# A change to a kernel

A Trainium2 kernel in raw Bass. Each change is traced through the code before it is run; then its result is given, and at the end why.

## The inputs

From the reference program:

~~~python
D_MODEL = 1024
BATCH = 1
SEQ = 256
DEPTH = 1
NORM_EPS = 1e-6
N_BRANCHES = 4
BRANCH_WIDTH = 512
D_FF = 4 * D_MODEL
Q_BLOCK = 128
DN_HEADS = 4
DN_HEAD_DIM = 128
DN_CONV = 4
DN_CHUNK = 64
MLA_HEADS = 4
MLA_Q_RANK = 256
MLA_KV_RANK = 128
MLA_NOPE = 128
MLA_ROPE = 64
MLA_V = 128
MLA_QK_DIM = MLA_NOPE + MLA_ROPE
ROPE_THETA = 10000.0
SG_GROUPS = 4
SG_GROUP_DIM = 128
SG_CHUNK = 128
FOX_HEADS = 4
FOX_HEAD_DIM = 128
IN_SPLITS = (
    3 * DN_HEADS * DN_HEAD_DIM,
    DN_HEADS * DN_HEAD_DIM,
    DN_HEADS,
    DN_HEADS,
    MLA_Q_RANK,
    MLA_KV_RANK,
    MLA_ROPE,
    SG_GROUPS * SG_GROUP_DIM,
    SG_GROUPS * SG_GROUP_DIM,
    3 * FOX_HEADS * FOX_HEAD_DIM,
    FOX_HEADS,
    N_BRANCHES * D_MODEL,
)
D_IN = sum(IN_SPLITS)
DEPTH_2 = 2
PLE_DIM = 256
N_EVEN = (DEPTH_2 + 1) // 2
N_ODD = DEPTH_2 // 2
SSD_HEADS = 16
SSD_HEAD_DIM = 64
SSD_INNER = SSD_HEADS * SSD_HEAD_DIM
SSD_GROUPS = 2
SSD_HPG = SSD_HEADS // SSD_GROUPS
SSD_STATE = 128
def setup_inputs(seed=0):
    out = dict(first_inputs(seed))
    for name, value in second_inputs(seed + 1).items():
        if name != "x":
            out[name + "_2"] = value
    return out
def setup_inputs(seed=0):
    import zlib
    import numpy as np
    out = dict(_drawn_inputs(seed))
    spreads = {}
    factors = {'mla_q_norm_g': 5.233,
     'mla_kv_norm_g': 3.37,
     'mla_qk_q_g': 5.053,
     'mla_qk_k_g': 5.242,
     'fox_q_norm_g': 4.035,
     'fox_k_norm_g': 4.323,
     'ssd_conv_b_2': 8.0,
     'ssd_d_2': 47.886,
     'ssd_norm_w_2': 200.0,
     'b_qkv_2': 8.0,
     'attn_sinks_2': 8.0,
     'b_o_2': 5.099,
     'b_ple_gate_2': 8.0,
     'dn_a_log': 32.6,
     'sg_v_norm_g': 3.476,
     'dn_dt_bias': 8.0,
     'dn_out_norm_g': 3.189}
    for name, (base, spread) in spreads.items():
        noise = np.random.default_rng([zlib.crc32(name.encode()), seed]).standard_normal(out[name].shape)
        drawn = base * np.exp(spread * noise) if base else spread * noise
        out[name] = jnp.asarray(drawn.astype(out[name].dtype))
    for name, factor in factors.items():
        out[name] = (out[name] * factor).astype(out[name].dtype)
    return out
~~~

## The kernel

This version passes the check below. Parts that the changes do not touch are left out, as marked.

~~~python
from contextlib import ExitStack
import numpy as np
import concourse.bass as bass
from concourse import mybir
F32 = mybir.dt.float32
F32R = mybir.dt.float32r
I32 = mybir.dt.int32
ACT = mybir.ActivationFunctionType
ALU = mybir.AluOpType
AX_X = mybir.AxisListType.X
P = 128
TOK = 256
NT = TOK // P
D = 1024
# ... lines 15 to 19 left out
W = 512
# ... lines 21 to 27 left out
SSD_H, SSD_D, SSD_N, SSD_G = 16, 64, 128, 2
# ... lines 29 to 41 left out
AHEAD = SPLIT - 1
# ... lines 43 to 90 left out
    for part, k0 in (("a", KD), ("b", 0)):
# ... lines 92 to 125 left out
    plan, at = {}, 0
# ... lines 127 to 156 left out
    at, cols = 0, []
# ... lines 158 to 170 left out
    out, at = {}, 0
# ... lines 172 to 175 left out
def build(nc, a, out):
# ... lines 177 to 183 left out
    with ctx:
# ... lines 185 to 192 left out
        XThi = sb("XThi", [P, KD, TOK], F32R)
        XTlo = sb("XTlo", [P, KD, TOK], F32R)
# ... lines 195 to 210 left out
        def con(name):
            at, n = C[name]
            return ct[:, at:at + n]
        ident = con("ident")
        ones = con("ones")
# ... lines 216 to 294 left out
        dtv = sb("dtv", [P, NT, SSD_H])
        da = sb("da", [P, NT, SSD_H])
        ea2 = sb("ea2", [P, SSD_H])
        acs = sb("acs", [P, 3, SSD_H])
        eac = sb("eac", [P, 2, SSD_H])
# ... lines 300 to 303 left out
        xdt = sb("xdt", [P, NT, D], where=m3a)
# ... lines 305 to 313 left out
        zz = sb("zz", [P, NT, D], where=m3)
        yd = sb("yd", [P, NT, D], where=m3)
        bmt = sb("bmt", [P, 2 * P], where=m3)
        cbm = sb("cbm", [P, 4, P], where=m3)
        em = sb("em", [P, 4, 4, P], where=m3)
        xe = sb("xe", [P, D], where=m3)
        hst = sb("hst", [P, D], where=m3)
        m3b = ExitStack()
        xbcT = sb("xbcT", [P, 12, TOK], where=m3b)
# ... lines 323 to 358 left out
        pm = ctx.enter_context(nc.psum_tensor("pm", [P, 4, BANK], F32))
# ... lines 360 to 367 left out
        S = {n: sem(n) for n in names}
# ... lines 369 to 378 left out
        def begun(name, n):
            return chunks[name][1] + n
# ... lines 381 to 440 left out
        def _(act):
            seq = [0]
            def link(ins):
                seq[0] += 1
                ins.then_inc(S["act_seq"], 1)
                act.wait_ge(S["act_seq"], seq[0])
            def fn(out_, in_, func, **k):
                return nc.scalar.activation(out_, in_, func, **k)
# ... lines 449 to 451 left out
            def high_halves(until):
                while split[0] < min(until, len(units)):
                    u = split[0]
                    w, k, nk, c0, width = units[u]
                    act.wait_ge(s_raw[u % RAW], 16 * arrived[u])
                    if u >= SPLIT:
                        act.wait_ge(S["w_used"], u - SPLIT + 1)
                    fn(whi[:, u % SPLIT, 0:nk, 0:width], raw[:, u % RAW, 0:nk, 0:width],
                       ACT.Copy).then_inc(S["w_hi"], 1)
                    split[0] += 1
# ... lines 462 to 468 left out
            def turn(name, hi, gain=None, first=0, stop=None):
                g0, n, nf = turns[name]
                for g in range(first, n if stop is None else stop):
# ... lines 472 to 474 left out
                    if gain is None:
                        fn(hi[:, 2 * g:2 * g + k, :], bank, ACT.Copy).then_inc(S["t_hi"], 1)
# ... lines 477 to 480 left out
            def turn_tile(name, hi, t):
                g0 = turns[name][0]
                for h in range(2):
# ... lines 484 to 486 left out
                    fn(hi[:, 4 * h:4 * h + 4, t * P:(t + 1) * P], bank, ACT.Copy).then_inc(S["t_hi"], 1)
# ... lines 488 to 504 left out
            fn(colA[:], pm[:, 0, 0:n_a], ACT.Copy)
            fn(colB[:], pm[:, 0, P:P + n_b], ACT.Copy).then_inc(S["cols"], 1)
# ... lines 507 to 527 left out
            fn(abc[:], accT("abc")[:, :, 0:ABC], ACT.Copy).then_inc(evac_at("abc")[0], 1)
# ... lines 529 to 536 left out
            sums = pm[:].rearrange("p a b -> p (a b)")
            link(fn(sums, sums, ACT.Ln, bias=eps6))
            logs()
            fn(sums, sums, ACT.Exp, scale=-0.5).then_inc(S["dn_rn"], 1)
            leave("z", zs[:], ACT.Silu)
            high_halves(begun("fq", 2) + AHEAD)
# ... lines 543 to 547 left out
            for j in range(2):
                fn(by_tile(d_br[diag(j)]), own(2, j), ACT.Copy)
# ... lines 550 to 553 left out
            high_halves(begun("fk", 3) + AHEAD)
            leave("fk", fx[:, :, W:2 * W])
            for s in range(6):
                for hf in range(2):
                    act.wait_ge(S["dn_t1"], 2 * s + hf + 1)
                    cols = slice(hf * TOK, (hf + 1) * TOK)
                    fn((d_t1 if s else d_x)[:, cols], pm[:, 2 * hf, 0:TOK], ACT.Copy).then_inc(S["dn_t1c"], 1)
# ... lines 561 to 565 left out
            fn(d_u, pm[:, 0:2, :].rearrange("p a b -> p (a b)"), ACT.Copy)
            fn(d_w.rearrange("p (k j s) -> p j k s", j=2, s=64), pm[:, 2:4, :].rearrange("p j (k s) -> p j k s", s=64), ACT.Copy).then_inc(S["dn_uws"], 1)
# ... lines 568 to 590 left out
            for t in range(NT):
                fn(abc[:, t, 8:8 + MLA_QR], abc[:, t, 8:8 + MLA_QR], ACT.Copy, scale=rs1[:, 24 + 2 * t:25 + 2 * t])
                last = fn(abc[:, t, 8 + MLA_QR:8 + 3 * P], abc[:, t, 8 + MLA_QR:8 + 3 * P], ACT.Copy,
                          scale=rs1[:, 25 + 2 * t:26 + 2 * t])
            last.then_inc(S["m_cn"], 1)
            high_halves(begun("gate0_0", 2) + AHEAD)
# ... lines 597 to 606 left out
            high_halves(begun("gate0_1", 3) + AHEAD)
# ... lines 608 to 615 left out
            fn(BRhi[:, branch_tiles(2), :].rearrange("p a b -> p (a b)"),
               pm[:, 0:2, :].rearrange("p a b -> p (a b)"), ACT.Copy).then_inc(S["s_hi"], 1)
# ... lines 618 to 624 left out
            for j in range(2):
                ready(f"ukv{j}")
                view = accT(f"ukv{j}").rearrange("p t (h d) -> p t h d", h=2)
                fn(mq[:, 1, :, 2 * j:2 * j + 2, 0:NOPE], view[:, :, :, 0:NOPE], ACT.Copy)
                fn(mv[:].rearrange("p t (h d) -> p t h d", h=4)[:, :, 2 * j:2 * j + 2, :],
                   view[:, :, :, NOPE:NOPE + P], ACT.Copy).then_inc(evac_at(f"ukv{j}")[0], 1)
# ... lines 631 to 633 left out
            for i in range(2):
                act.wait_ge(S["m_ss"], i + 1)
                rstd(rs[:, 8 * i:8 * i + 8], ss[:, 8 * i:8 * i + 8], QK, eps6).then_inc(S["m_rn"], 1)
                if i == 0:
                    squared(1)
                    high_halves(begun("gate2_0", 3) + AHEAD)
            gate(2, 0)
            high_halves(begun("br2_0", 0) + AHEAD)
            act.wait_ge(S["m_tn"], 1)
            fn(mT[:].rearrange("p a b -> p (a b)"), pm[:].rearrange("p a b -> p (a b)"), ACT.Copy)\
# ... lines 644 to 646 left out
            fn(mR[:].rearrange("p a b -> p (a b)"), pm[0:ROPE].rearrange("p a b -> p (a b)"), ACT.Copy)\
                .then_inc(S["m_trc"], 1)
            high_halves(begun("br2_0", 2) + AHEAD)
            act.wait_ge(S["f_t"], 1)
            for i in range(2):
                last = fn(fT[:, 4 * i:4 * i + 4, :].rearrange("p a b -> p (a b)"),
                          pm[:, 2 * i:2 * i + 2, :].rearrange("p a b -> p (a b)"), ACT.Copy,
                          scale=acol(("fox_q_norm_g", "fox_k_norm_g")[i]))
            last.then_inc(S["f_tc"], 1)
            high_halves(begun("br2_1", 1) + AHEAD)
# ... lines 657 to 666 left out
            def probabilities1(st):
                act.wait_ge(S["a_pt"], st + 1)
                fn(pT[:, st % 2], scores(st), ACT.Copy).then_inc(S["a_ptc"], 1)
            def outputs1(st):
                act.wait_ge(S["a_o"], st + 1)
                fn(heads_tiles(BRhi, st), pm[:, 2 * (st % 2), :], ACT.Copy).then_inc(S["a_hi"], 1)
            exponentials1(0)
            high_halves(begun("br2_1", 2) + AHEAD)
# ... lines 675 to 678 left out
            high_halves(begun("gate1_0", 1) + AHEAD)
            outputs1(1)
            high_halves(begun("gate1_0", 2) + AHEAD)
            exponentials1(2)
            high_halves(begun("gate1_0", 3) + AHEAD)
# ... lines 684 to 694 left out
            high_halves(begun("wo0", 1) + AHEAD)
# ... lines 696 to 709 left out
            fn(rb[:], pm[:, 0, 0:TOK], ACT.Copy).then_inc(S["r_rowc"], 1)
            for c in range(DFF // W):
# ... lines 712 to 716 left out
                fn(FFhi[:, 4 * c:4 * c + 4, :], f1s[:], ACT.Copy).then_inc(S["f1_hi"], 1)
# ... lines 718 to 725 left out
            def silu2(j):
                act.wait_ge(*evac_at(f"xbc{j}"))
                fn(xbcT[:, 4 * j:4 * j + 4, :], xbcT[:, 4 * j:4 * j + 4, :], ACT.Silu).then_inc(S["silu2"], 1)
# ... lines 729 to 731 left out
            silu2(1)
            high_halves(landed("dt") + AHEAD)
            logs()
            fn(ea2[:], headv("ssd_a_log"), ACT.Exp)
            act.wait_ge(S["dt_in"], 1)
            fn(sp_y[:], sp_y[:], ACT.Exp, scale=-1.0).then_inc(S["dt_e"], 1)
            high_halves(begun("xbc2", 2) + AHEAD)
            act.wait_ge(S["dt_done"], 1)
            fn(zz[:, :, 0:ZA], accT("dt")[:, :, SSD_H:], ACT.Silu).then_inc(evac_at("dt")[0], 1)
            high_halves(landed("xbc2") + AHEAD)
# ... lines 742 to 752 stand in the diff
            def squares(b):
                act.wait_ge(S["b_yd"], b + 1)
                t, cols = b // 2, slice((b % 2) * W, (b % 2 + 1) * W)
                return fn((xe, hst)[t][:, cols], yd[:, t, cols], ACT.Square, accum_out=ss[:, b:b + 1])
            for hb in range(8):
                act.wait_ge(S["b_e0"], hb + 1)
                row = pm[:, row_bank(hb), :]
                fn(row, row, ACT.Exp).then_inc(S["b_e"], 1)
                if hb == 1:
                    leave("mz1", zz[:, :, ZA + ZB:D], ACT.Silu)
                    logs()
                if hb in (1, 4, 7):
                    high_halves(begun("sc0", (1, 4, 7).index(hb)) + AHEAD)
                if hb in (4, 6):
                    squares(hb // 2 - 2)
# ... lines 768 to 770 left out
            for c in range(2):
# ... lines 772 to 774 left out
                fn(BYhi[:, 8 + 4 * c:12 + 4 * c, :], accF(f"sb{c}"), ACT.Copy).then_inc(S["c_hi"], 1)
# ... lines 776 to 786 left out
            def feed_forward(i):
# ... lines 788 to 797 left out
                for c in range(-(-DFF2 // W)):
# ... lines 799 to 805 left out
                    fn(Hhi[:, 4 * c:4 * c + nf, :], fh[:, 0:nf, :], ACT.Copy).then_inc(S["h_hi"], 1)
# ... lines 807 to 815 left out
                def sigmoid(part, view):
                    act.wait_ge(S["g_x"], 2 * i + part + 1)
# ... lines 818 to 834 left out
            high_halves(begun("aq0", 2) + AHEAD)
# ... lines 836 to 848 left out
            for kv in range(AKV):
                here, there = 64 * (kv % 2), 64 * (1 - kv % 2)
                last = fn(akd[there:there + 64, kv, :], akr[here:here + 64, kv // 2, :], ACT.Copy)
# ... lines 852 to 862 left out
            def probabilities(st):
                act.wait_ge(S["a_pt"], st + 5)
                fn(wPT2[:, st % 2], scores(st), ACT.Copy).then_inc(S["a_ptc"], 1)
            def outputs(st):
                act.wait_ge(S["a_o"], st + 5)
                fn(AThi[:, st, :], pm[:, 2 * (st % 2), 0:TOK], ACT.Copy).then_inc(S["a_hi"], 1)
# ... lines 869 to 883 left out
        def _(v):
            seq = [0]
            V = nc.vector
            def link(ins):
                seq[0] += 1
                ins.then_inc(S["dve_seq"], 1)
                v.wait_ge(S["dve_seq"], seq[0])
# ... lines 891 to 905 left out
            def turn_tile(name, hi, lo, t):
                g0 = turns[name][0]
                for h in range(2):
# ... lines 909 to 911 left out
                    part = slice(4 * h, 4 * h + 4), slice(t * P, (t + 1) * P)
                    V.tensor_tensor(lo[:, part[0], part[1]], bank, hi[:, part[0], part[1]].bitcast(F32),
# ... lines 914 to 916 left out
            def variance(out_, sums, n, eps):
                return V.tensor_scalar(out_, sums, 1.0 / n, eps, ALU.mult, ALU.add)
# ... lines 919 to 922 left out
            def refine_columns(first, n):
                cols = [slice(c, c + 1) for c in range(first, first + n)]
# ... lines 925 to 966 left out
            for t in range(NT):
                last = V.tensor_scalar(ang_0[:, t], con("freq"), posf[:, t:t + 1], None, ALU.mult)
# ... lines 969 to 986 left out
            for j, name in enumerate(("dq", "dk", "dv")):
# ... lines 988 to 999 left out
                if j == 0:
                    v.wait_ge(S["s_wt"], 1)
                    V.tensor_tensor(swT[:], pm[:, 3, :].rearrange("p (g t) -> p g t", g=4),
                                    con("tri").unsqueeze(1).to_broadcast([P, 4, P]), ALU.mult)
# ... lines 1004 to 1032 left out
            sums = pm[:, 0, 0:16].rearrange("p (k h) -> p k h", h=4)
            V.tensor_copy(ncs[:], pm[:, 0, 16:24].rearrange("p (t h) -> p t h", t=NT))
            link(V.tensor_copy(gcs[:, 0:2, :], sums[:, 0:2, :]))
            V.tensor_tensor(gcs[:, 2:4, :], sums[:, 2:4, :], gcs[:, 0:2, :], ALU.subtract).then_inc(S["dn_gcs"], 1)
# ... lines 1037 to 1063 left out
            def level_mask(s):
                V.tensor_tensor(by_tile(d_mls[s % 2]), by_tile(d_lt),
                                con(f"lvl{s}").unsqueeze(1).to_broadcast([P, 8, 64]), ALU.mult).then_inc(S["dn_ml"], 1)
            level_mask(0)
            v.wait_ge(S["dn_ml"], 1)
            V.tensor_tensor(by_tile(d_y), con("identc").unsqueeze(1).to_broadcast([P, 8, 64]), by_tile(d_mls[0]),
# ... lines 1070 to 1074 left out
            for s in range(2, 6):
                for hf in range(2):
                    half = slice(hf * TOK, (hf + 1) * TOK)
                    v.wait_ge(S["dn_pq"], 2 * (s - 2) + hf + 1)
                    V.tensor_tensor(d_x[:, half], d_x[:, half], pm[:, 2 * hf + 1, 0:TOK], ALU.subtract)\
                        .then_inc(S["dn_xn"], 1)
                    V.tensor_tensor(d_y[:, half], d_y[:, half], pm[:, 2 * hf, 0:TOK], ALU.subtract)\
# ... lines 1082 to 1089 left out
            for hf in range(2):
                half = slice(hf * TOK, (hf + 1) * TOK)
                v.wait_ge(S["dn_pq"], 8 + hf + 1)
                V.tensor_tensor(d_y[:, half], d_y[:, half], pm[:, 2 * hf, 0:TOK], ALU.subtract).then_inc(S["dn_y"], 1)
# ... lines 1094 to 1159 left out
            for g in range(4):
                half = pm[:, g // 2, (g % 2) * TOK:(g % 2 + 1) * TOK].rearrange("p (n t) -> p n t", n=NT)
                last = V.scalar_tensor_tensor(out=half, in0=half, scalar=acol("sg_v_norm_g", g),
# ... lines 1163 to 1168 left out
            for h in range(4):
                row = pm[:, 2 + h // 2, (h % 2) * TOK:(h % 2) * TOK + TOK]
                V.scalar_tensor_tensor(out=fD[:, h, 0:P], in0=row[:, 0:P], scalar=ncs[:, 0, h:h + 1],
                                       in1=con("causal0"), op0=ALU.subtract, op1=ALU.add)
# ... lines 1173 to 1284 left out
            def per_head(col):
                return col.unsqueeze(col.ndim).to_broadcast(list(col.shape) + [SSD_D])
            def by_head(ap):
                return ap.rearrange("p (h d) -> p h d", d=SSD_D)
            for j in range(3):
                v.wait_ge(S["w_used"], landed(f"xbc{j}"))
                for back in range(4):
                    for f in range(4 * j, 4 * j + 4):
                        w, x = bcol("ssd_conv_w", 12 * (3 - back) + f), accF(f"xbc{j}")[:, f % 4, 0:TOK - back]
                        if back == 0:
                            last = V.tensor_scalar(xbcT[:, f, :], x, w, bcol("ssd_conv_b", f), ALU.mult, ALU.add)
                        else:
                            last = V.scalar_tensor_tensor(out=xbcT[:, f, back:], in0=x, scalar=w,
                                                          in1=xbcT[:, f, back:], op0=ALU.mult, op1=ALU.add)
# ... lines 1299 to 1301 left out
                if j == 1:
                    turn("p0", PThi, PTlo)
                    v.wait_ge(S["w_used"], landed("dt"))
                    gd = accT("dt")[:, :, 0:SSD_H]
                    link(V.tensor_tensor(gd, gd, headv("ssd_dt_bias").unsqueeze(1).to_broadcast([P, NT, SSD_H]),
# ... lines 1307 to 1311 left out
                    for t in range(NT):
                        V.tensor_tensor(by_head(yd[:, t, :]),
                                        by_head(pm[:, 2 * t:2 * t + 2, :].rearrange("p a b -> p (a b)")),
                                        per_head(headv("ssd_d")), ALU.mult)
                    v.wait_ge(S["dt_e"], 1)
                    softplus = softplus_tail(logit[:], sp_y[:], SSD_H,
                                             acc[:, chunks["dt"][0] % 2, 0, SSD_H + ZA:BANK], 0, 32)
                    V.tensor_copy(dtv[:], softplus)
                    V.scalar_tensor_tensor(out=da[:], in0=softplus, scalar=-1.0,
                                           in1=ea2[:].unsqueeze(1).to_broadcast([P, NT, SSD_H]),
                                           op0=ALU.mult, op1=ALU.mult).then_inc(S["dt_done"], 1)
            v.wait_ge(S["dt_done"], 1)
            for t in range(NT):
# ... lines 1325 to 1338 stand in the diff
            link(V.tensor_tensor(by_head(off), by_head(off), per_head(eac[:, 0, :]), ALU.mult))
            V.tensor_tensor(yd[:, 1, :], off, yd[:, 1, :], ALU.add).then_inc(S["s_yod"], 1)
            def short_input(c):
                v.wait_ge(S["w_used"], landed(f"sh{c}"))
                v.wait_ge(*evac_at(f"sc{c}"))
                gated = accF(f"sh{c}")
                link(V.tensor_tensor(gated, gated, scc[:], ALU.mult))
                for back in range(3):
                    for f in range(4):
                        w = bcol("sc_conv_w", 8 * (2 - back) + 4 * c + f)
                        x = gated[:, f, 0:TOK - back]
# ... lines 1350 to 1367 left out
            def decays(hb):
                c, first = hb // 4, 8 * (hb // 2 % 2) + 4 * (hb % 2)
                v.wait_ge(S["b_row"], hb + 1)
                for r in range(4):
                    row = pm[:, row_bank(hb), r * P:(r + 1) * P]
                    last = V.scalar_tensor_tensor(out=row, in0=row, scalar=acs[:, c, first + r:first + r + 1],
                                                  in1=con("strict"), op0=ALU.subtract, op1=ALU.mult)
                last.then_inc(S["b_e0"], 1)
            def products(hb):
                v.wait_ge(S["b_e"], hb + 1)
                if hb >= 4:
                    v.wait_ge(S["b_y"], hb - 3)
                V.scalar_tensor_tensor(out=em[:, hb % 4], in0=pm[:, row_bank(hb), :].rearrange("p (r s) -> p r s", s=P),
                                       scalar=1.0, in1=cbm[:, hb // 2, :].unsqueeze(1).to_broadcast([P, 4, P]),
                                       op0=ALU.min, op1=ALU.mult).then_inc(S["b_m"], 1)
            def finished(b):
                y = yd[:, b // 2, (b % 2) * W:(b % 2 + 1) * W]
                v.wait_ge(S["b_y"], 2 * b + 2)
                link(V.tensor_tensor(pm[:, 2, :], pm[:, 2, :], y, ALU.add))
                v.wait_ge(*evac_at("dt"))
                for c in range(2):
                    v.wait_ge(*evac_at(f"mz{c}"))
                V.tensor_tensor(y, pm[:, 2, :], zz[:, b // 2, (b % 2) * W:(b % 2 + 1) * W], ALU.mult)\
                    .then_inc(S["b_yd"], 1)
            decays(0)
            decays(1)
            for hb in range(8):
                products(hb)
                if hb < 6:
                    decays(hb + 2)
                if hb % 2:
                    finished(hb // 2)
            short_input(0)
            v.wait_ge(S["y_ss"], 1)
            link(variance(rv[:, 0:4], ss[:, 0:4], W, 1e-5))
            refine_columns(0, 4)
            y4 = yd[:].rearrange("p t (g d) -> p (t g) d", g=2)
            for k in range(4):
                last = V.tensor_scalar(y4[:, k, :], y4[:, k, :], rs[:, k:k + 1], None, ALU.mult)
            last.then_inc(S["y_n"], 1)
            short_output(0)
            short_input(1)
            short_output(1)
            turn("y", BYhi[:, 0:8, :], BYlo[:, 0:8, :], lambda f: bcol("ssd_norm_w", f))
            def staged(turned, t, c):
# ... lines 1413 to 1424 left out
            def normed(n, at, turned, t):
# ... lines 1426 to 1435 left out
                for c in range(2):
                    cols = slice(c * W, (c + 1) * W)
# ... lines 1438 to 1461 left out
            def feed_forward(i):
# ... lines 1463 to 1477 left out
                def gate(part, c, t, whole=True):
                    cols = slice(c * W, (c + 1) * W)
# ... lines 1480 to 1484 left out
                    v.wait_ge(S["g_s"], 2 * i + part + 1)
# ... lines 1486 to 1489 left out
                    v.wait_ge(S["x_end"], 2 * i + part + 1)
                    if whole:
                        V.engine_nop().then_inc(evac_at(name)[0], 1)
                both = slice(0, NT)
# ... lines 1494 to 1499 left out
                else:
                    v.wait_ge(S["t_half"], 5)
                    gate(1, 1, slice(0, 1), False)
                    v.wait_ge(S["w_used"], landed("pg1_1"))
                    gate(2, 1, slice(1, 2))
# ... lines 1505 to 1548 left out
        def _(pe):
            T = nc.tensor
            def turn(name, src, first=0, stop=None):
                g0, n, nf = turns[name]
                for g in range(first, n if stop is None else stop):
                    if g0 + g >= 4:
                        pe.wait_ge(S["t_lo"], g0 + g - 3)
                    for f in range(min(2, nf - 2 * g)):
                        for t in range(NT):
                            k = 2 * g + f
                            last = T.transpose(pm[:, (g0 + g) % 4, f * TOK + t * P:f * TOK + (t + 1) * P],
                                               src[:, t, k * P:(k + 1) * P], ident)
                    last.then_inc(S["t_pe"], 1)
            def turn_tile(name, n, t):
                for h in range(2):
                    g = turns[name][0] + 2 * t + h
                    pe.wait_ge(S["xh"], 4 * n + 2 * t + h + 1)
                    for f in range(4):
                        k = 4 * h + f
                        last = T.transpose(pm[:, g % 4, f * P:(f + 1) * P], X[:, t, k * P:(k + 1) * P], ident)
# ... lines 1569 to 1576 left out
            def unit_T(name, u, hi, lo, t):
                n, first, _, kt, width, _, _ = chunks[name]
                s, tok = u % SPLIT, slice(t * P, (t + 1) * P)
# ... lines 1580 to 1587 left out
            def tiles_apart(name, hi, lo, half, between=None, apart=APART):
# ... lines 1589 to 1591 left out
                for t in range(NT):
# ... lines 1593 to 1598 left out
                    if t == 0 and half:
# ... lines 1600 to 1602 left out
            def product(name, hi, lo, start=0, stop=None, ready=None):
# ... lines 1604 to 1607 left out
                for u in range(first + start, end if stop is None else first + stop):
# ... lines 1609 to 1612 left out
                    for i in range(units[u][2]):
# ... lines 1614 to 1616 left out
                        if mode == "T":
                            for t in range(NT):
                                tok = slice(t * P, (t + 1) * P)
# ... lines 1620 to 1623 left out
                        else:
                            for f in range(width // P):
                                o = acc[:, n % 2, f // 2, (f % 2) * TOK:(f % 2 + 1) * TOK]
                                fs = slice(f * P, (f + 1) * P)
# ... lines 1628 to 1633 left out
            def mm(o, lhs, rhs, start=True, stop=True, **k):
                return T.matmul(o, lhs, rhs, start=start, stop=stop, **k)
# ... lines 1636 to 1638 left out
            T.transpose(pm[:, 3, 0:P], ident, ident).then_inc(S["eye"], 1)
            pe.wait_ge(S["r_in"], 32)
            T.transpose(pm[:, 0, 0:n_a], rowsA[0:n_a, :], ident[0:n_a, 0:n_a])
            T.transpose(pm[:, 0, P:P + n_b], rowsB[0:n_b, :], ident[0:n_b, 0:n_b]).then_inc(S["cols"], 1)
# ... lines 1643 to 1654 left out
            for g in range(4):
                last = T.transpose(pm[:, 3, g * P:(g + 1) * P], sw[:, g, :], ident)
# ... lines 1657 to 1659 left out
            def from_x(name, start=0, stop=None):
                product(name, XThi, XTlo, start, stop)
# ... lines 1662 to 1673 left out
            mm(pm[:, 0, 20:24], con("tri"), nlf[:, 1, :], start=False).then_inc(S["dn_gc"], 1)
# ... lines 1675 to 1697 left out
            for i in range(0, 1024, P):
                T.transpose(flat(i), kT[:, i:i + P], ident)
                last = T.transpose(flat(2 * BANK + i), d_v[:, i:i + P], ident)
            last.then_inc(S["dn_kv"], 1)
            from_x("fk", 3, 4)
            from_x("fv", 0, 1)
            pe.wait_ge(S["dn_vb"], 1)
            pe.wait_ge(S["dn_y1"], 1)
            def blocks(hf, bank, lhs, rhs):
                for k in range(4):
                    for j in range(2):
                        at = slice(hf * TOK + 64 * k, hf * TOK + 64 * k + 64)
                        moving = ident[diag(j), diag(j)] if rhs is None else rhs[diag(j), at]
                        last = mm(pm[diag(j), 2 * hf + bank, 64 * k:64 * k + 64], lhs[diag(j), at], moving)
# ... lines 1712 to 1714 left out
            from_x("fv", 1, 2)
            for s in range(1, 6):
# ... lines 1717 to 1728 left out
                from_x(*(("fv", s + 1, s + 2) if s < 3 else ("sv", s - 3, s - 2)))
            pe.wait_ge(S["dn_y"], 3)
            for i in range(8):
                at, cols = slice(64 * i, 64 * i + 64), slice(P * i, P * i + P)
                for j in range(2):
                    mm(flat(P * i)[diag(j)], d_y[diag(j), at], d_vb[diag(j), cols])
            for i in range(8):
                for j in range(2):
                    last = mm(pm[:, 2 + j, 64 * i:64 * i + 64], d_kbe[diag(j), P * i:P * i + P],
                              d_y[diag(j), 64 * i:64 * i + 64])
            last.then_inc(S["dn_uw"], 1)
            from_x("sv", 3, 4)
            from_x("su", 0, 1)
            for n in range(4):
                t, r = n // 2, 64 * (n % 2)
                rows = slice(r, r + 64)
# ... lines 1745 to 1747 left out
                if n:
                    pe.wait_ge(S["sc_s"], n)
                    for h in range(4):
                        last = mm(pm[rows, 0, h * P:(h + 1) * P], d_w[:, tile(h) + r:tile(h) + r + 64],
                                  d_s[:, h * P:(h + 1) * P])
                    last.then_inc(S["sc_ws"], 1)
                    from_x(*(("su", 2, 3), ("gate0_0", 0, 1), ("gate0_0", 2, 3))[n - 1])
                    for h in range(4):
                        mm(o_bank[:, h * P:(h + 1) * P], qT[:, tile(h) + r:tile(h) + r + 64],
                           d_s[:, h * P:(h + 1) * P], start=h == 0, stop=False, skip_group_check=True)
                pe.wait_ge(S["sc_vn"], n + 1)
                for h in range(4):
                    i = tile(h)
                    last = mm(o_bank[:, h * P:(h + 1) * P], d_at[rows, i // 2:i // 2 + 64], d_vn[rows, i:i + P],
                              start=n == 0 and h == 0, stop=True, skip_group_check=True)
                    if n < 3:
                        last = mm(pm[:, 3, h * P:(h + 1) * P], d_kdec[rows, i:i + P], d_vn[rows, i:i + P])
                last.then_inc(S["sc_su"], 1)
                from_x(*(("su", 1, 2), ("su", 3, 4), ("gate0_0", 1, 2), ("gate0_0", 3, 4))[n])
            from_x("gate0_1", 0, 3)
# ... lines 1768 to 1771 left out
            from_x("gate0_1", 3, 4)
            def half(name, hi, lo, u, i):
                n, first, _, kt, width, mode, _ = chunks[name]
                if u == 0 and i == 0:
                    enter(name)
                if i == 0:
                    pe.wait_ge(S["w_lo"], first + u + 1)
                at, k = (first + u) % SPLIT, UK * u + i
                wh, wl = whi[:, at, i, 0:width], wlo[:, at, i, 0:width]
                if mode == "F":
                    for f in range(width // P):
                        o = acc[:, n % 2, f // 2, (f % 2) * TOK:(f % 2 + 1) * TOK]
                        fs = slice(f * P, (f + 1) * P)
                        T.matmul(o, wh[:, fs], hi[:, k, :], start=k == 0 and f % 2 == 0, stop=False,
                                 skip_group_check=True)
                        T.matmul(o, wh[:, fs], lo[:, k, :], start=False, stop=False, skip_group_check=True)
                        last = T.matmul(o, wl[:, fs], hi[:, k, :], start=False, stop=k == kt - 1,
                                        skip_group_check=True)
                else:
                    for t in range(NT):
                        tok = slice(t * P, (t + 1) * P)
                        o = acc[:, n % 2, t, 0:width]
                        T.matmul(o, hi[:, k, tok], wh, start=k == 0 and name not in CONTINUED, stop=False)
                        T.matmul(o, hi[:, k, tok], wl, start=False, stop=False)
                        last = T.matmul(o, lo[:, k, tok], wh, start=False, stop=k == kt - 1 and name not in PARTIAL)
                if i == 1:
                    last.then_inc(S["w_used"], 1)
# ... lines 1799 to 1801 left out
            def score1(st):
# ... lines 1803 to 1806 left out
                for j in range(2):
                    h = 2 * (st % 2) + j
                    for t in range(NT):
                        o = scores(st)[:, j, P * t:P * t + P * (t + 1)]
                        n = P * (t + 1)
                        if st < 2:
                            mm(o, mT[:, h, t * P:(t + 1) * P], mT[:, 4 + h, 0:n], stop=False)
                            last = mm(o, mR[:, h, t * P:(t + 1) * P], mR[:, 4 + h, 0:n], start=False)
                        else:
                            last = mm(o, fT[:, h, t * P:(t + 1) * P], fT[:, 4 + h, 0:n])
                last.then_inc(S["a_sc"], 1)
            def transposed1(st):
                pe.wait_ge(S["a_p"], st + 1)
                for j in range(2):
                    for k in range(3):
                        last = T.transpose(scores(st)[:, j, k * P:(k + 1) * P],
                                           pS[:, st % 2, j, k * P:(k + 1) * P], ident)
                last.then_inc(S["a_pt"], 1)
            def mixed1(st):
                pe.wait_ge(S["a_ptc"], st + 1)
                for j in range(2):
# ... lines 1828 to 1831 left out
                    mm(o, values[0], pt[:, 0:2 * P], stop=False)
                    last = mm(o[:, P:TOK], values[1], pt[:, 2 * P:3 * P], start=False)
# ... lines 1834 to 1836 left out
            for g in range(4):
                for n in range(NT):
                    last = mm(pm[:, g // 2, (g % 2) * TOK + n * P:(g % 2) * TOK + (n + 1) * P],
# ... lines 1840 to 1842 left out
            for h in range(4):
                row = pm[:, 2 + h // 2, (h % 2) * TOK:(h % 2 + 1) * TOK]
                mm(row, nlf[:, 0, h:h + 1].to_broadcast([P, P]), span("tri", "ones"), stop=False)
                last = mm(row[:, P:TOK], nlf[:, 1, h:h + 1].to_broadcast([P, P]), con("tri"), start=False)
# ... lines 1847 to 1852 left out
            from_x("gate2_0")
            from_x("gate2_1")
            pe.wait_ge(S["m_rope"], 2)
            for i in range(2):
                for h in range(4):
                    for t in range(NT):
                        last = T.transpose(flat((i * 4 + h) * TOK + t * P), mq[:, i, t, h, 0:NOPE], ident)
# ... lines 1860 to 1863 left out
            for i in range(2):
                for h in range(4):
                    for t in range(NT):
                        last = T.transpose(flat((i * 4 + h) * TOK + t * P)[0:ROPE], mq[:, i, t, h, NOPE:QK], ident)
# ... lines 1868 to 1871 left out
            for k in range(8):
                for t in range(NT):
                    last = T.transpose(flat(k * TOK + t * P), fx[:, t, k * P:(k + 1) * P], ident)
# ... lines 1875 to 1880 left out
            half("gate1_0", XThi, XTlo, 0, 0)
            transposed1(0)
            half("gate1_0", XThi, XTlo, 0, 1)
            mixed1(0)
            transposed1(1)
            half("gate1_0", XThi, XTlo, 1, 0)
            mixed1(1)
            half("gate1_0", XThi, XTlo, 1, 1)
            score1(2)
            from_x("gate1_0", 2, 3)
            score1(3)
            from_x("gate1_0", 3, 4)
            half("gate1_1", XThi, XTlo, 0, 0)
            transposed1(2)
            half("gate1_1", XThi, XTlo, 0, 1)
            mixed1(2)
            transposed1(3)
            half("gate1_1", XThi, XTlo, 1, 0)
            half("gate1_1", XThi, XTlo, 1, 1)
            mixed1(3)
            from_x("gate1_1", 2, 4)
            from_branch("br1_0")
            from_branch("br1_1")
            from_x("gate3_0")
            from_x("gate3_1")
# ... lines 1906 to 1924 left out
            for t in range(NT):
                last = mm(pm[:, 0, t * P:(t + 1) * P], rs[:, t:t + 1].to_broadcast([P, P]), ident)
# ... lines 1927 to 1945 left out
            pe.wait_ge(*turned("p0")(0))
            for t in range(NT):
                for f in range(8):
                    last = T.transpose(flat(t * D + f * P), xbcT[:, f, t * P:(t + 1) * P], ident)
            last.then_inc(S["s_xs"], 1)
            product("xbc2", XThi, XTlo, 1, 4)
            from_x("mz0")
            from_x("mz1", 0, 1)
            pe.wait_ge(S["s_xd"], 2)
            pe.wait_ge(S["silu2"], 3)
# ... lines 1956 to 1970 stand in the diff
            for g in range(2):
                last = mm(pm[:, 2 + g, :], bmt[:, g * P:(g + 1) * P], xe[:, g * W:(g + 1) * W])
            last.then_inc(S["s_st"], 1)
            from_x("mz1", 3, 4)
            pe.wait_ge(S["s_stc"], 1)
            for g in range(2):
                last = mm(pm[:, 2 + g, :], xbcT[:, 10 + g, P:2 * P], hst[:, g * W:(g + 1) * W])
            last.then_inc(S["s_yo"], 1)
            def rows(hb):
                c, first = hb // 4, 8 * (hb // 2 % 2) + 4 * (hb % 2)
                if hb >= 3:
                    pe.wait_ge(S["b_m"], hb - 2)
                elif hb == 2:
                    pe.wait_ge(S["s_yod"], 1)
                for r in range(4):
                    last = mm(pm[:, row_bank(hb), r * P:(r + 1) * P],
                              da[:, c, first + r:first + r + 1].to_broadcast([P, P]), con("tri"))
                last.then_inc(S["b_row"], 1)
            def heads_out(hb):
                b, half = hb // 2, hb % 2
                pe.wait_ge(S["b_m"], hb + 1)
                if b and not half:
                    pe.wait_ge(S["b_yd"], b)
                for r in range(4):
                    at = (4 * half + r) * SSD_D
                    x = (b % 2) * W + at
                    last = mm(pm[:, 2, at:at + SSD_D], em[:, hb % 4, r, :], xdt[:, b // 2, x:x + SSD_D])
                last.then_inc(S["b_y"], 1)
            rows(0)
            rows(1)
# ... lines 2001 to 2008 stand in the diff
            from_x("sh0")
            from_x("sb0")
            from_x("sc1")
            from_x("sh1")
            from_x("sb1")
            for c in range(2):
                product(f"mo{c}a", BYhi[:, KD:], BYlo[:, KD:], ready=lambda j: (S["c_lo"], j // 2 + 1))
            pe.wait_ge(S["y_n"], 1)
            turn("y", yd)
            product("mo0b", BYhi[:, 0:KD], BYlo[:, 0:KD], ready=turned("y"))
# ... lines 2019 to 2049 left out
            def score(st):
# ... lines 2051 to 2055 left out
                for j in range(2):
                    r = slice(64 * j, 64 * j + 64)
                    keys = akr[r, kv // 2, :] if kv % 2 == j else akd[r, kv, :]
                    mm(scores(st)[:, j, 0:P], aqT[r, st, 0:P], keys[:, 0:P])
                    last = mm(scores(st)[:, j, P:3 * P], aqT[r, st, P:TOK], keys)
                last.then_inc(S["a_sc"], 1)
            def transposed(st):
                pe.wait_ge(S["a_p"], st + 5)
                for h in range(2):
                    for j in range(3):
                        last = T.transpose(scores(st)[:, h, j * P:(j + 1) * P],
                                           wS2[:, st % 2, h, j * P:(j + 1) * P], ident)
                last.then_inc(S["a_pt"], 1)
            def mixed(st):
                kv = st // 2
                pe.wait_ge(S["a_ptc"], st + 5)
                for j in range(2):
                    o = pm[64 * j:64 * j + 64, 2 * (st % 2), 0:TOK]
                    pt = wPT2[:, st % 2, j]
                    mm(o, av[:, 0, kv * AD:(kv + 1) * AD], pt[:, 0:2 * P], stop=False)
                    last = mm(o[:, P:TOK], av[:, 1, kv * AD:(kv + 1) * AD], pt[:, 2 * P:3 * P], start=False)
                last.then_inc(S["a_o"], 1)
            def query(k):
                half("aq1", XThi, XTlo, k // 2, k % 2)
            def out_tile(name, at, i):
                half(name, AThi[:, at:at + 2], ATlo[:, at:at + 2], 0, i)
            def between(st):
# ... lines 2083 to 2095 left out
                else:
                    half("ao0c", AThi[:, 4:8], ATlo[:, 4:8], 0, st - 6)
# ... lines 2098 to 2173 left out
~~~

## The check

Each version is built for the chip and then run in the instruction-level simulator with its race detector on. The run must end, and the outputs must be finite and agree with the reference within bounds. A version can fail by a data race, a semaphore race, a deadlock, NaN or inf, wrong values, a read of memory that it has not written, or a refusal by the build. The simulator fills memory that was never written with NaN and refuses most reads of bytes that still belong to an earlier tile.

## Change 1, to the kernel above

~~~diff
--- before.py
+++ after.py
@@ -742,11 +742,10 @@
             silu2(2)
             leave("mz0", zz[:, :, ZA:ZA + ZB], ACT.Silu)
             logs()
-            high_halves(begun("mz1", 1) + AHEAD)
             act.wait_ge(S["s_bt"], 1)
-            fn(bmt[:], pm[:, 1, 0:2 * P], ACT.Copy).then_inc(S["s_btc"], 1)
             act.wait_ge(S["s_acc"], 1)
             fn(eac[:], acs[:, 1:3, :], ACT.Exp).then_inc(S["s_eac"], 1)
+            fn(bmt[:], pm[:, 3, 0:2 * P], ACT.Copy).then_inc(S["s_btc"], 1)
             high_halves(begun("mz1", 3) + AHEAD)
             act.wait_ge(S["s_st"], 1)
             fn(hst[:], pm[:, 2:4, :].rearrange("p a b -> p (a b)"), ACT.Copy).then_inc(S["s_stc"], 1)
@@ -1325,14 +1324,16 @@
                 x = by_head(pm[:, 2 * t:2 * t + 2, :].rearrange("p a b -> p (a b)"))
                 V.tensor_tensor(by_head(xdt[:, t, :]), x, per_head(dtv[:, t, :]), ALU.mult).then_inc(S["s_xd"], 1)
             v.wait_ge(S["s_cb"], 1)
-            V.tensor_tensor(cbm[:], pm[:, 0, :].rearrange("p (k s) -> p k s", s=P),
+            V.tensor_tensor(cbm[:], pm[:, 2, :].rearrange("p (k s) -> p k s", s=P),
                             con("tri").unsqueeze(1).to_broadcast([P, 4, P]), ALU.mult)
             v.wait_ge(S["s_ac"], 1)
-            sums = pm[:, 2, 0:3 * SSD_H].rearrange("p (k h) -> p k h", k=3)
+            sums = pm[:, 3, 2 * P:2 * P + 3 * SSD_H].rearrange("p (k h) -> p k h", k=3)
             link(V.tensor_copy(acs[:, 0:2, :], sums[:, 0:2, :]))
             V.tensor_tensor(acs[:, 2, :], sums[:, 2, :], acs[:, 0, :], ALU.subtract).then_inc(S["s_acc"], 1)
             v.wait_ge(S["s_eac"], 1)
-            V.tensor_tensor(by_head(xe[:]), by_head(xdt[:, 0, :]), per_head(eac[:, 1, :]), ALU.mult)\
+            link(V.tensor_tensor(acs[:, 2, :], eac[:, 1, :], dtv[:, 0, :], ALU.mult))
+            V.tensor_tensor(by_head(xe[:]), by_head(pm[:, 0:2, :].rearrange("p a b -> p (a b)")),
+                            per_head(acs[:, 2, :]), ALU.mult)\
                 .then_inc(S["s_xe"], 1)
             v.wait_ge(S["s_yo"], 1)
             off = pm[:, 2:4, :].rearrange("p a b -> p (a b)")
@@ -1956,15 +1957,15 @@
             for c in range(2):
                 for g in range(2):
                     k = 2 * c + g
-                    last = mm(pm[:, 0, k * P:(k + 1) * P], xbcT[:, 8 + g, c * P:(c + 1) * P],
+                    last = mm(pm[:, 2, k * P:(k + 1) * P], xbcT[:, 8 + g, c * P:(c + 1) * P],
                               xbcT[:, 10 + g, c * P:(c + 1) * P])
             last.then_inc(S["s_cb"], 1)
             for g in range(2):
-                last = T.transpose(pm[:, 1, g * P:(g + 1) * P], xbcT[:, 8 + g, 0:P], ident)
+                last = T.transpose(pm[:, 3, g * P:(g + 1) * P], xbcT[:, 8 + g, 0:P], ident)
             last.then_inc(S["s_bt"], 1)
             for c in range(2):
-                mm(pm[:, 2, c * SSD_H:(c + 1) * SSD_H], con("tri"), da[:, c, :])
-            mm(pm[:, 2, 2 * SSD_H:3 * SSD_H], ones, da[:, 0, :]).then_inc(S["s_ac"], 1)
+                mm(pm[:, 3, 2 * P + c * SSD_H:2 * P + (c + 1) * SSD_H], con("tri"), da[:, c, :])
+            mm(pm[:, 3, 2 * P + 2 * SSD_H:2 * P + 3 * SSD_H], ones, da[:, 0, :]).then_inc(S["s_ac"], 1)
             from_x("mz1", 1, 3)
             pe.wait_ge(S["s_btc"], 1)
             pe.wait_ge(S["s_xe"], 1)
@@ -2001,8 +2002,9 @@
             from_x("sc0", 0, 1)
             rows(2)
             for hb in range(8):
-                if hb in (0, 3, 6):
-                    from_x("sc0", hb // 3 + 1, hb // 3 + 2)
+                if hb % 4:
+                    part = 2 + hb - 1 - hb // 4
+                    half("sc0", XThi, XTlo, part // 2, part % 2)
                 heads_out(hb)
                 if hb < 5:
                     rows(hb + 3)
~~~

### Trace

1. The diff, hunk by hunk.
- ScalarE: one `high_halves(begun("mz1", 1) + AHEAD)` is removed. The `bmt` copy moves behind the `eac` Exp and reads `pm[:, 3, 0:2 * P]` instead of bank 1. Semaphores `s_bt`, `s_acc`, `s_eac`, `s_btc`.
- VectorE: `cbm` reads bank 2 instead of 0. `sums` is read from bank 3, columns 256 to 303. A new linked product overwrites `acs[:, 2, :]`. `xe` is formed from `pm[:, 0:2, :]` and `acs[:, 2, :]`.
- TensorE: the C·B matmuls go to bank 2, the B transposes to bank 3 columns 0 to 255, the cumulative sums to bank 3 columns 256 to 303.
- TensorE: the last three units of `sc0` are issued as six `half` calls.

2. The removed `high_halves` call. It splits weight units up to `begun("mz1", 1) + AHEAD` = first + 1 + SPLIT − 1, with `first = chunks["mz1"][1]`. Each unit carries a wait on `s_raw`, a wait on `w_used` and an increment of `w_hi`. These are not lost: `split[0]` persists, so the later call `high_halves(begun("mz1", 3) + AHEAD)` emits them. The question is whether TensorE needs one of those units before ScalarE reaches that later call.

3. ScalarE's new path to that call is `s_bt` ≥ 1, `s_acc` ≥ 1, the Exp, the copy. TensorE raises `s_cb`, `s_bt` and `s_ac` after `from_x("mz1", 0, 1)` and before `from_x("mz1", 1, 3)`. So only unit first + 0 must be split beforehand. The old position of the removed call was after `silu2(2)`, and TensorE ran `from_x("mz1", 0, 1)` on unit first + 0. Is first + 0 covered by the earlier `high_halves(landed("xbc2") + AHEAD)`? Between the end of `xbc2` and first lie the units of `mz0`. The removed call's last unit, u = first + SPLIT − 1, waits on `w_used` ≥ first, so that call served run-ahead over SPLIT units. The earlier call covers units below landed("xbc2") + SPLIT − 1. It reaches first + 0 when `mz0` has at most SPLIT − 2 units.

4. `SPLIT`, `landed` and the unit count of `mz0` are left out. One printed line bears on it: ScalarE runs `leave("mz0", ...)` before the removed call, so, unless the left-out `leave` splits units itself, all of `mz0` was already covered by the earlier call. Whether one further unit is covered depends on the unseen constant. If it is not, TensorE waits on `w_lo` for first + 0 while ScalarE waits on `s_bt`, which is a cycle. This stays open as a possible deadlock, and the printed lines do not establish it.

5. Units first + 1 and first + 2. If those units are not split yet, TensorE blocks in `from_x("mz1", 1, 3)` until ScalarE reaches the later call. ScalarE needs only `s_acc` for that, which VectorE raises after `s_cb` and `s_ac`, both already issued. The later call's last unit is first + SPLIT + 1 and waits on `w_used` ≥ first + 2, met inside `from_x("mz1", 1, 3)`. The low halves come from left-out code. VectorE's printed waits here (`s_eac`) are met before the call, so no cycle forms through them.

6. TensorE's new writes into banks 2 and 3. These banks held tile 1 of x from the transposes `flat(t * D + f * P)`. The readers are the `yd` products and the `xdt` products on VectorE. TensorE passes `pe.wait_ge(S["s_xd"], 2)` first, and the second increment sits on the `xdt` product for t = 1, which follows the `yd` reads in VectorE's FIFO queue. Both banks are free.

7. Bank 2, `cbm`. The four matmuls write k = 0 to 3, columns 0 to 511, each with start and stop, and VectorE reads after `s_cb` ≥ 1. During that read TensorE writes, of `pm`'s banks, bank 3 only. The next write to bank 2 is the state matmul, behind `pe.wait_ge(S["s_xe"], 1)`, an increment from a later VectorE instruction. Ordered.

8. Bank 3, the shared one. TensorE writes the transposes (columns 0 to 255, `s_bt`), then the three sums at 256, 272 and 288, ending at 304 ≤ 512 (`s_ac`). The Trainium skill, "PSUM — Partial Sum Buffer", states that two engines on one bank and quadrant collide even at disjoint columns and even read against read, and that a start flag clears bits but not data. So the transposed data survives the later start matmuls, and three accesses need ordering. VectorE reads `sums` after `s_ac`, when all TensorE writes are complete, since matmuls complete in program order. ScalarE's `bmt` copy now follows `act.wait_ge(S["s_acc"], 1)`, whose increment sits on VectorE's last read of `sums`. That places it after both TensorE's writes and VectorE's reads. TensorE's next write to bank 3 waits on `s_btc`. VectorE next touches bank 3 after `s_yo`. No overlap remains.

9. `acs[:, 2, :]` overwritten. ScalarE reads `acs[:, 1:3, :]` in the Exp that raises `s_eac`, and VectorE waits on `s_eac` ≥ 1 before the new write. VectorE's earlier write of the same bytes is ordered through `s_acc` and `s_eac`. The `link` orders the new write before `xe` reads it. `dtv` was written before `dt_done`, on which VectorE waited. `decays` reads `acs[:, c, ...]` with c = hb // 4, so 0 or 1 only. Shapes are all [128, 16].

10. `xe`. The old value was x·dtv·eac[1]; the new one is x·(eac[1]·dtv), equal up to rounding. Banks 0 and 1 still hold tile 0 of x, because both former writers moved away. One tensor input is in PSUM, the same form as the `xdt` product. The next writes to banks 0 and 1 are `rows(0)` and `rows(1)`, issued after TensorE's wait on `s_xe`. `xe`'s earlier users are unchanged.

11. The `half` calls. `part = 2 + hb - 1 - hb // 4`: hb = 1, 2, 3 give 2, 3, 4, and hb = 5, 6, 7 give 5, 6, 7. That is (u, i) = (1,0), (1,1), (2,0), (2,1), (3,0), (3,1): each half once, in order, with one `w_used` increment per unit. u is never 0, so `enter` is not repeated and no start flag is set; `stop` falls on the last k.

12. Supply of those units. Unit u needs `w_lo` ≥ first + u + 1, with first now that of `sc0`. ScalarE splits up to begun("sc0", 0) + AHEAD at its hb = 1, begun 1 at hb = 4, begun 2 at hb = 7. Units 1, 2, 3 are now first needed at hb = 1, 3, 6, against 0, 3, 6 before: equal or later. Conversely, ScalarE's call at hb = 4 waits on `w_used` ≥ begun("sc0", 1) − 0 for its last unit, met by `from_x("sc0", 0, 1)` or earlier; the call at hb = 7 needs at most unit 1 used, raised at TensorE's hb = 2. With last unit first + n + SPLIT − 2, the wait is `w_used` ≥ first + n − 1, lower still than just stated. Both are met well ahead.

13. Weighing. The bank moves, the `acs` reuse and the `half` schedule all close on printed lines. The riskiest new access is the `bmt` copy from bank 3, closed by `act.wait_ge(S["s_acc"], 1)` before it and the `s_btc` wait after it. The one open item is the coverage of `mz1` unit 0 in step 4, a possible deadlock resting on left-out constants. The forecast is a pass.

Verdict before the run: it passes the check (chance of passing: 77 in 100).

### Result

The version passed the check. It also gave the right result on a Trainium2 chip.

## Why change 1 passed

A near version failed with a data race:

~~~text
PsumBankConflict: PSUM bank conflict (core 0): Activation READ(pm) and the earlier PE WRITE(pm) both use PSUM bank 7, partitions 0-31, and nothing orders them: the earlier instruction is PE instruction #3571 and engine Activation is only synchronized with PE instructions through #3568.
Prior Instruction I-8988 :  PE Matmult out=[dt.float32@pm_set+1824:[[2048, 128], [1, 16]]] in=[dt.float32@da_set:[[32, 128], [1, 16]], dt.float32@ct_set+546:[[1954, 128], [1, 128]]] start_tensor_calc=True stop_tensor_calc=True tile_size=(128, 128) tile_position=(0, 0)  update:S[s_ac]++1
[cut]
~~~

From that version to this one (the hunks that bear on the fault; 3 others are left out):

~~~diff
--- before.py
+++ after.py
@@ -744,12 +744,12 @@
             logs()
             act.wait_ge(S["s_bt"], 1)
-            fn(bmt[:], pm[:, 3, 0:2 * P], ACT.Copy).then_inc(S["s_btc"], 1)
             act.wait_ge(S["s_acc"], 1)
             fn(eac[:], acs[:, 1:3, :], ACT.Exp).then_inc(S["s_eac"], 1)
+            fn(bmt[:], pm[:, 3, 0:2 * P], ACT.Copy).then_inc(S["s_btc"], 1)
             high_halves(begun("mz1", 3) + AHEAD)
             act.wait_ge(S["s_st"], 1)
             fn(hst[:], pm[:, 2:4, :].rearrange("p a b -> p (a b)"), ACT.Copy).then_inc(S["s_stc"], 1)
             def squares(b):
-                act.wait_ge(S["b_yd"], 2 * b + 2)
+                act.wait_ge(S["b_yd"], b + 1)
                 t, cols = b // 2, slice((b % 2) * W, (b % 2 + 1) * W)
                 return fn((xe, hst)[t][:, cols], yd[:, t, cols], ACT.Square, accum_out=ss[:, b:b + 1])
~~~

The weak point is bank 3 of `pm`, now shared: B transposes in columns 0 to 255 (`s_bt`), three sum matmuls in 256 to 303 (`s_ac`), a VectorE reader and a ScalarE reader. The Trainium skill, "PSUM — Partial Sum Buffer", gives the rule: two engines must not touch one bank and quadrant at once, even at disjoint columns, so the guard goes by bank. The message agrees.

The near version copied `fn(bmt[:], pm[:, 3, 0:2 * P], ACT.Copy)` right after `act.wait_ge(S["s_bt"], 1)`. The message's prior write has offset 1824 = 3·512 + 288, width 16, update `s_ac`: the `mm(..., ones, da[:, 0, :])` line. ScalarE is synchronized through PE #3568 and the write is #3571, which fits the three sums issued after the transpose raising `s_bt`. The reader is cut off, but the `bmt` copy is the only ScalarE instruction that the near version prints between its waits on `s_bt` and `s_acc`, so it is the reader synchronized no further than `s_bt`.

This version puts the copy behind `act.wait_ge(S["s_acc"], 1)`. VectorE raises `s_acc` on its last read of `sums`, after `v.wait_ge(S["s_ac"], 1)`, so the copy follows all three matmuls and also VectorE's reads (that read-read collision: not run). `pe.wait_ge(S["s_btc"], 1)` holds back the next write. Before the change the wait on `s_bt` sufficed because the transposes had bank 1 alone and the sums went to bank 2.

The trace in hindsight. Step 8 decided it, naming the `s_acc` wait and the bank rule. Step 12 is false at "waits on `w_used` ≥ begun("sc0", 1) − 0": the last unit is first + SPLIT − 1, so the wait is `w_used` ≥ first, which is begun("sc0", 0); the step's closing formula gives that value. Step 4's "all of `mz0` was already covered by the earlier call" and step 5's "TensorE blocks ... until ScalarE reaches the later call" rested on the left-out `leave`, `landed` and `SPLIT`; step 10's next writers rested on the left-out `row_bank`. The pass, with a correct chip run, settles step 4's doubt: no deadlock forms over `mz1` unit 0.

To carry over. When a change packs a second result into a PSUM bank and quadrant, check that each reader is ordered before or after every other engine's write and read there, not only after the producer of its own columns.
